# A change to a kernel

A Trainium2 kernel in Tile. Each change is traced through the code before it is run; then its result is given, and at the end why.

## The inputs

From the reference program:

~~~python
D_MODEL = 1024
BATCH = 1
SEQ = 512
DEPTH = 2
CHUNK = 64
N_A_LAYERS = DEPTH // 2
N_B_LAYERS = DEPTH - N_A_LAYERS
A_HEADS = 8
A_KEY_DIM = 128
A_VAL_DIM = D_MODEL // A_HEADS
A_FORGET_DIM = A_HEADS * A_KEY_DIM
A_IN_DIM = 2 * A_FORGET_DIM + 2 * D_MODEL
B_HEADS = 16
B_HEAD_DIM = D_MODEL // B_HEADS
B_DIM = B_HEADS * B_HEAD_DIM
B_PAST_CHUNKS = 8
B_BAND = (B_PAST_CHUNKS + 1) * CHUNK
REL_CLIP = 256
N_REL = REL_CLIP + CHUNK
FFN_DIM = -(-8 * D_MODEL // (3 * 256)) * 256
NORM_EPS = 1e-6
N_MOD = 6
MASK_VALUE = -1e30
MIN_FORGET = 1e-30
kernel_name = "yoco_hgrn2_chunk_band_attention_trunk"
_drawn_inputs = setup_inputs
def setup_inputs(seed: int = 0) -> dict:
    key = jax.random.key(seed)
    ks = jax.random.split(key, 24)
    f32 = jnp.float32
    nrm = lambda k, shape, s: jax.random.normal(k, shape, f32) * s
    D = D_MODEL
    return {
        "x": nrm(ks[0], (BATCH, SEQ, D), 1.0),
        "c": nrm(ks[1], (BATCH, D), 1.0),
        "mod_w": nrm(ks[2], (DEPTH, D, N_MOD * D), 0.5 * D ** -0.5),
        "mod_b": nrm(ks[3], (DEPTH, N_MOD * D), 0.02),
        "norm_mix": 1.0 + nrm(ks[4], (DEPTH, D), 0.02),
        "norm_ffn": 1.0 + nrm(ks[5], (DEPTH, D), 0.02),
        "ffn_w_in": nrm(ks[6], (DEPTH, D, 2 * FFN_DIM), D ** -0.5),
        "ffn_w_out": nrm(ks[7], (DEPTH, FFN_DIM, D), FFN_DIM ** -0.5),
        "a_w_in": nrm(ks[8], (N_A_LAYERS, D, A_IN_DIM), D ** -0.5),
        "a_w_out": nrm(ks[9], (N_A_LAYERS, D, D), D ** -0.5),
        "a_lb": nrm(ks[10], (N_A_LAYERS, A_FORGET_DIM), 1.0),
        "a_out_norm": 1.0 + nrm(ks[11], (N_A_LAYERS, A_VAL_DIM), 0.02),
        "kv_norm": 1.0 + nrm(ks[12], (D,), 0.02),
        "kv_mod_w": nrm(ks[13], (D, 2 * D), 0.5 * D ** -0.5),
        "kv_mod_b": nrm(ks[14], (2 * D,), 0.02),
        "kv_w": nrm(ks[15], (D, 2 * B_DIM), D ** -0.5),
        "b_w_q": nrm(ks[16], (N_B_LAYERS, D, B_DIM), D ** -0.5),
        "b_w_o": nrm(ks[17], (N_B_LAYERS, B_DIM, D), B_DIM ** -0.5),
        "b_rel_bias": nrm(ks[18], (N_B_LAYERS, N_REL, B_HEADS), 0.5),
        "final_norm": 1.0 + nrm(ks[19], (D,), 0.02),
    }
def setup_inputs(seed=0):
    import zlib
    import numpy as np
    out = dict(_drawn_inputs(seed))
    spreads = {}
    factors = {'norm_mix': 8.0,
     'norm_ffn': 6.835,
     'a_out_norm': 8.0,
     'kv_norm': 8.0,
     'kv_mod_b': 8.0,
     'b_rel_bias': 2.705,
     'final_norm': 2.838}
    for name, (base, spread) in spreads.items():
        noise = np.random.default_rng([zlib.crc32(name.encode()), seed]).standard_normal(out[name].shape)
        drawn = base * np.exp(spread * noise) if base else spread * noise
        out[name] = __import__('jax').numpy.asarray(drawn.astype(out[name].dtype))
    for name, factor in factors.items():
        out[name] = (out[name] * factor).astype(out[name].dtype)
    return out
~~~

## The kernel

This version passes the check below. Parts that the changes do not touch are left out, as marked.

~~~python
from contextlib import ExitStack
import numpy as np
import concourse.bass as bass
import concourse.tile as tile
from concourse import mybir
from concourse._compat import with_exitstack
F32 = mybir.dt.float32
F32R = mybir.dt.float32r
U8 = mybir.dt.uint8
AF = mybir.ActivationFunctionType
ALU = mybir.AluOpType
P = 128
D = 1024
S = 512
KT = D // P
NB = S // P
FF = 2816
FT = FF // P
AH = 8
BH = 16
BD = 64
NREL = 320
EPS = 1e-6
NEG = -1e30
MIN_FORGET = 1e-30
C_C = 0
C_MB = 8
C_KVB = C_MB + 96
C_NM = C_KVB + 16
C_NF = C_NM + 16
C_KVN = C_NF + 16
C_FIN = C_KVN + 8
C_LB = C_FIN + 8
C_ON = C_LB + 8
NCOL = C_ON + 1
FAST = (0, 1)
PLAIN = 4
# ... lines 38 to 46 stand in the diff
    T, A, V, G = nc.tensor, nc.scalar, nc.vector, nc.gpsimd
    cst = ctx.enter_context(tc.tile_pool(name="cst", bufs=1))
    wp = ctx.enter_context(tc.tile_pool(name="wp", bufs=3))
    sm = ctx.enter_context(tc.tile_pool(name="sm", bufs=3))
    pp = ctx.enter_context(tc.tile_pool(name="pp", bufs=8, space=bass.MemoryType.PSUM))
    def bank(name):
        return pp.tile([P, S], F32, tag="ps", name=name)
    cols = cst.tile([P, NCOL], F32, tag="cols", name="cols")
    nc.sync.dma_start(cols, d["cols"])
# ... lines 56 to 63 stand in the diff
    V.memset(mean_col, 1.0 / D)
    eps = cst.tile([P, 1], F32, tag="eps", name="eps")
    V.memset(eps, EPS)
    nhalf = cst.tile([P, 8], F32, tag="nhalf", name="nhalf")
    V.memset(nhalf, -0.5)
    lb = cst.tile([P, AH], F32, tag="lb", name="lb")
    oml = cst.tile([P, AH], F32, tag="oml", name="oml")
    lbt = sm.tile([P, AH], F32, tag="lbt", name="lbt")
    V.tensor_sub(lbt, cols[:, C_LB:C_LB + AH], cols[:, C_LB:C_LB + AH])
    lbe = sm.tile([P, AH], F32, tag="lbe", name="lbe")
    A.activation(lbe, lbt, AF.Exp)
    lbr = sm.tile([P, AH], F32, tag="lbr", name="lbr")
    V.reciprocal(lbr, lbe)
    lbs = sm.tile([P, AH], F32, tag="lbs", name="lbs")
    V.tensor_mul(lbs, lbe, lbr)
    V.tensor_sub(lb, lbs, lbs)
    V.tensor_scalar(oml, lb, -1.0, 1.0, op0=ALU.mult, op1=ALU.add)
    cact = cst.tile([P, KT], F32, tag="cact", name="cact")
    csig = sm.tile([P, KT], F32, tag="csig", name="csig")
    A.activation(csig, cols[:, C_C:C_C + KT], AF.Sigmoid)
    V.tensor_mul(cact, cols[:, C_C:C_C + KT], csig)
    def by_transfer(key):
        return key[0] in [f"f{layer}" for layer in FAST] and key[1] == PLAIN - 1
    def split(raw, nk, n, nm, tag, key):
        wh = wp.tile([P, nk, n], F32R, tag=tag + "h", name=f"{nm}_h")
        wl = wp.tile([P, nk, n], F32R, tag=tag + "l", name=f"{nm}_l")
        A.activation(wh, raw, AF.Copy)
        if by_transfer(key):
            A.activation(wl, raw, AF.Copy, scale=-1.0)
            G.dma_start(out=wl, in_=raw, accum_op=ALU.add)
        else:
            low = V.tensor_sub(wl, raw, wh)
            if key[0] in ("av", "g", "zf", "q", "ao") or key[1] == "o":
                state["mods_after"] = low
        return wh, wl
# ... lines 99 to 101 left out
    state = {"loaded": 0, "split": 0, "used": 0}
    raws = {}
    LOAD_AHEAD, SPLIT_AHEAD = 2, 1
    def load(n):
        while state["loaded"] < min(n, len(plan)):
            key, src, nk, n_ = plan[state["loaded"]]
            nm = "_".join(str(x) for x in key)
            raws[key] = wp.tile([P, nk, n_], F32, tag="raw", name=f"r_{nm}")
            nc.sync.dma_start(raws[key], src)
            state["loaded"] += 1
    def fetch(i, ahead):
        load(i + LOAD_AHEAD + 1)
        if i + ahead + 1 < len(plan) and by_transfer(plan[i + ahead + 1][0]):
            ahead += 1
        while state["split"] < min(i + ahead + 1, len(plan)) and plan[state["split"]][0][-1] not in ("c1", "c2"):
            key, _, nk, n = plan[state["split"]]
            nm = "_".join(str(x) for x in key)
            raw = raws.pop(key)
            ready[key] = split(raw, nk, n, nm, "w", key)
            if key in shifts:
                sh = shifts[key]
                pa = sm.tile([P, S], F32, tag="et", name=f"wsh_{nm}", bufs=2)[:, 0:P]
                V.tensor_scalar_mul(pa, raw[:, 0, :], sh[:, 0:1])
                for kt in range(1, nk):
                    V.scalar_tensor_tensor(pa, raw[:, kt, :], sh[:, kt:kt + 1], pa, op0=ALU.mult, op1=ALU.add)
                partial[key] = pa
            state["split"] += 1
    def weight(key, ahead=SPLIT_AHEAD):
        assert plan[state["used"]][0] == key, (plan[state["used"]][0], key)
        fetch(state["used"], ahead)
        state["used"] += 1
        return ready.pop(key)
    def take(key):
        assert plan[state["used"]][0] == key, (plan[state["used"]][0], key)
        load(state["used"] + LOAD_AHEAD + 1)
        state["used"] += 1
        state["split"] = state["used"]
        return raws.pop(key)
    def mm3(ps, w, kt, u, start, stop):
        wh, wl = w
        uh, ul = u
        T.matmul(ps, wh[:, kt, :], uh, start=start, stop=False)
        T.matmul(ps, wh[:, kt, :], ul, start=False, stop=False)
        T.matmul(ps, wl[:, kt, :], uh, start=False, stop=stop)
    def proj(key, u, res, kts=range(KT)):
        w = weight(key)
        ps = bank("_".join(str(x) for x in key))
        for kt in range(KT):
            mm3(ps, w, kt, u[kt], kt == 0, kt == KT - 1)
            if kt == KT - 1:
                res.append(ps)
            yield
    def proj_tok(key, u, res):
        pss = [bank("_".join(str(x) for x in key) + f"_{b}") for b in range(NB)]
        for kp in range(KT // 2):
            wh, wl = weight(key + (kp,))
            for k2 in range(2):
                kt = 2 * kp + k2
                uh, ul = u[kt]
                for b in range(NB):
                    c = slice(b * P, (b + 1) * P)
                    T.matmul(pss[b], uh[:, c], wh[:, k2, :], start=kt == 0, stop=False)
                    T.matmul(pss[b], uh[:, c], wl[:, k2, :], start=False, stop=False)
                    T.matmul(pss[b], ul[:, c], wh[:, k2, :], start=False, stop=kt == KT - 1)
# ... lines 166 to 168 left out
    def usplit(pool, tag, src, nm):
        uh = pool.tile([P, S], F32R, tag=tag + "h", name=nm + "h")
        ul = pool.tile([P, S], F32R, tag=tag + "l", name=nm + "l")
        A.activation(uh, src, AF.Copy)
        V.tensor_sub(ul, src, uh)
        return uh, ul
    def square_into(acc, j, nm, c=slice(0, S)):
        if j == 0:
            A.activation(acc[:, c], h[0][:, c], AF.Square)
            return
        sq = sm.tile([P, S], F32, tag="sq", name=f"{nm}_sq{j}_{c.start}", bufs=2)
        if j < KT - 1 or nm == "n0":
            A.activation(sq[:, c], h[j][:, c], AF.Square)
        else:
            V.tensor_mul(sq[:, c], h[j][:, c], h[j][:, c])
        V.tensor_add(acc[:, c], acc[:, c], sq[:, c])
    def mean_square(acc, nm, b0=0, b1=NB):
        pst = bank(f"{nm}_ss{b0}")
        for b in range(b0, b1):
            T.matmul(pst[:, b:b + 1], acc[:, b * P:(b + 1) * P], mean_col, start=True, stop=True)
        return pst
    def rstd(pst, nm, b0=0, b1=NB):
        n = b1 - b0
        ms = sm.tile([P, NB], F32, tag="ms", name=f"{nm}_ms{b0}")
        A.activation(ms[:, 0:n], pst[:, b0:b1], AF.Identity, bias=eps)
        rs = sm.tile([P, NB], F32, tag="rs", name=f"{nm}_rs{b0}")
        G.tensor_tensor(rs[:, 0:n], ms[:, 0:n], nhalf[:, 0:n], op=ALU.pow)
        return rs
    def bcast(rs, nm, b0=0, b1=NB):
        n = b1 - b0
        dg = sm.tile([P, NB, P], F32, tag="ut", name=f"{nm}_dg{b0}", bufs=2)
        rb = bank(f"{nm}_rb{b0}")
        for b in range(n):
            V.tensor_scalar_mul(dg[:, b, :], ident, rs[:, b:b + 1])
            T.matmul(rb[:, b * P:(b + 1) * P], ones, dg[:, b, :], start=True, stop=True)
        return rb[:, 0:n * P]
    def rstd_bcast(pst, nm, b0=0, b1=NB):
        return bcast(rstd(pst, nm, b0, b1), nm, b0, b1)
    def scaled(j, a, nm):
        uh = cst.tile([P, S], F32R, tag=f"uh{j}", name=f"{nm}h{j}", bufs=1)
        ul = cst.tile([P, S], F32R, tag=f"ul{j}", name=f"{nm}l{j}", bufs=1)
        state["scaled"] = A.activation(uh, h[j], AF.Identity, scale=a)
        V.scalar_tensor_tensor(ul, h[j], a, uh, op0=ALU.mult, op1=ALU.subtract)
        return uh, ul
    def early_pair(keys, us, acc, nm):
# ... lines 214 to 220 left out
        pst = mean_square(acc, nm)
        go(EARLY[0], EARLY[1])
        rb = rstd_bcast(pst, nm)
        go(EARLY[1], KT)
        pb = bank(nm + "_b")
# ... lines 226 to 229 left out
        rbs = sm.tile([P, S], F32, tag="sq", name=nm + "_rbs", bufs=2)
        A.activation(rbs, rb, AF.Copy)
        outs = []
        for i, ps in enumerate(pss):
# ... lines 234 to 237 left out
    def modulated(pool, tag, j, rb, a, sh, nm):
        t = sm.tile([P, S], F32, tag="ut", name=f"{nm}_t{j}", bufs=2)
        V.scalar_tensor_tensor(t, h[j], a, rb, op0=ALU.mult, op1=ALU.mult)
        uh = pool.tile([P, S], F32R, tag=f"{tag}h{j}", name=f"{nm}h{j}", bufs=1)
        ul = pool.tile([P, S], F32R, tag=f"{tag}l{j}", name=f"{nm}l{j}", bufs=1)
# ... lines 243 to 245 left out
    def mod_vectors(names, extra=None):
        steps = [(vectors.index(v), j) for v in names for j in range(KT)]
        ahead = 2 if extra else 1
        rows, raw = {}, None
# ... lines 250 to 258 left out
        for n, (i, j) in enumerate(steps):
            load_row(n + ahead)
            if j == 0:
                raw = sm.tile([P, KT], F32, tag="mcol", name=f"mcol{i}", bufs=2)
# ... lines 263 to 270 left out
        for _ in gen:
# ... lines 272 to 276 left out
    def residual(j, ps, g, c=slice(0, S)):
# ... lines 278 to 295 left out
            state["mods_after"] = V.scalar_tensor_tensor(los[j][e], t, sh[:, k:k + 1], his[j][:, q, :],
                                                         op0=ALU.add, op1=ALU.subtract)
# ... lines 298 to 317 left out
    def ffn(layer, z0, u, g2, side, finish):
        nm = f"f{layer}"
        fast = layer in FAST
        with tc.tile_pool(name=nm, bufs=1) as fp:
# ... lines 322 to 330 left out
            def activated(n):
                if not fast or n == FT - 1:
                    return sm.tile([P, S], F32, tag="sq", name=f"{nm}_at{n}", bufs=2)
# ... lines 334 to 341 left out
                sg = sm.tile([P, S], F32, tag="ut", name=f"{nm}_s{n}", bufs=2)
# ... lines 343 to 381 left out
            if fast:
                pss = [bank(f"{nm}_o{n}_0") for n in range(2)]
                for ci, (k0, nk) in enumerate(chunks):
                    ws = [weight((nm, "o", n, ci)) for n in range(2)]
                    for kt in range(nk):
# ... lines 387 to 389 left out
                        for w, ps in zip(ws, pss):
                            mm3(ps, w, kt, a[k], k == 0, k == FT - 1)
                    for _ in range(2):
# ... lines 393 to 396 left out
            for n in range(2 if fast else 0, KT):
                ws = []
                cuts = (slice(0, S),) if n < KT - 1 or not layer else (slice(0, CUT), slice(CUT, S))
                for c in cuts:
                    ps = bank(f"{nm}_o{n}_{c.start}")
                    for ci, (k0, nk) in enumerate(chunks):
                        if c.start == 0:
                            ws.append(weight((nm, "o", n, ci)))
                        for kt in range(nk):
# ... lines 406 to 408 left out
                            mm3(ps[:, c], ws[ci], kt, [x[:, c] for x in a[k]], k == 0, k == FT - 1)
                        for _ in range(1 + (fast and ci == 0)):
# ... lines 411 to 414 left out
    def fast_tiles(fp, nm, slot, activated, kept, side):
        H = S // 2
        ops = {}
        def halves(key, raw, n_):
            wh = wp.tile([P, n_, 4, P], F32R, tag="wh", name=f"{key}_h")
            wl = wp.tile([P, n_, 4, P], F32R, tag="wl", name=f"{key}_l")
            A.activation(wh, raw, AF.Copy)
            V.tensor_sub(wl, raw, wh)
            return [(wh[:, i], wl[:, i]) for i in range(n_)]
        def prepare(n):
            m = f"{nm}_{n}"
            c1 = take((nm, n, "c1")).rearrange("p (o j) c -> p o j c", o=2)
            c2 = take((nm, n, "c2")).rearrange("p (o j) c -> p o j c", o=2)
            x1 = fp.tile([P, 2, 4, P], F32, tag="x1", name=f"{m}_x1")
            x2 = fp.tile([P, 2, 4, P], F32, tag="x2", name=f"{m}_x2")
            b11, b21, b22, b12 = c1[:, 0], c1[:, 1], c2[:, 0], c2[:, 1]
            t2, t1, t3, t4 = x1[:, 0], x1[:, 1], x2[:, 0], x2[:, 1]
            ops[n, 1], ops[n, 2] = halves(f"{m}_w1", c1, 2)
            V.tensor_sub(t1, b12, b11)
            V.tensor_sub(t2, b22, t1)
            yield
            ops[n, 6], ops[n, 5] = halves(f"{m}_w2", x1, 2)
            V.tensor_sub(t3, b22, b12)
            V.tensor_sub(t4, b21, t2)
            yield
            ops[n, 7], ops[n, 4] = halves(f"{m}_w3", x2, 2)
            yield
            ops[n, 3], = halves(f"{m}_w4", c2[:, 0:1], 1)
            yield
        def stream():
            for n in range(PLAIN, FT):
                yield from prepare(n)
        def product(n, i, ps, s, start, stop):
            wh, wl = ops.pop((n, i))
            for j in range(4):
                uh, ul = slot(j, s)
                f = start and j == 0
                T.matmul(ps, wh[:, j, :], uh, start=f, stop=False, skip_group_check=True)
                T.matmul(ps, wh[:, j, :], ul, start=False, stop=False, skip_group_check=True)
                T.matmul(ps, wl[:, j, :], uh, start=False, stop=stop and j == 3, skip_group_check=True)
        chunks = stream()
        done = {"n": 0}
        def ahead(upto):
            while done["n"] < upto and next(chunks, chunks) is not chunks:
                done["n"] += 1
        AHEAD = 2
        for i, n in enumerate(range(PLAIN, FT)):
            at = activated(n)
            r1, r2, r3 = (bank(f"{nm}_r{q}_{n}")[:, 0:H] for q in (1, 2, 3))
            pu = sm.tile([P, 2, H], F32, tag="ut", name=f"{nm}_pu{n}", bufs=2)
            qu = sm.tile([P, 2, H], F32, tag="et", name=f"{nm}_qu{n}", bufs=2)
# ... lines 466 to 469 left out
            A.activation(p1, r1, AF.Copy)
            product(n, 5, r2, 4, True, True)
            A.activation(p5, r2, AF.Copy)
            ahead(4 * i + 2 + AHEAD)
            product(n, 6, r1, 5, False, True)
            A.activation(u2, r1, AF.Copy)
# ... lines 476 to 480 left out
            A.activation(u3, r1, AF.Copy)
            ahead(4 * i + 4 + AHEAD)
            product(n, 3, r2, 7, False, True)
            V.tensor_add(row2, u3, p5)
            V.tensor_add(row1, r2, u2)
            V.tensor_mul(row1, row1, p1)
            product(n, 4, r1, 2, False, True)
            A.activation(p5, r1, AF.Silu)
            last = V.tensor_mul(row2, row2, p5)
            kept(n, at)
            if i % 3:
                state["mods_after"] = last
                next(side, None)
        state["mods_after"] = last
        fetch(state["used"] - 1, 1)
    mods = ctx.enter_context(ExitStack())
    mp = mods.enter_context(tc.tile_pool(name="mods", bufs=2))
    crow = mp.tile([P, D], F32, tag="crow", name="crow", bufs=1)
    mix = ctx.enter_context(ExitStack())
    hp = mix.enter_context(tc.tile_pool(name="hgrn", bufs=1))
# ... lines 501 to 527 stand in the diff
        mw = mrow.pop((j, v))
# ... lines 529 to 573 stand in the diff
        qq, f = early.get(p) or (hp.tile([P, 2, 2, S], F32, tag="qq", name=f"qq{p}", bufs=2),
                                 hp.tile([P, 2, S], F32, tag="f", name=f"f{p}", bufs=2))
        ks = hp.tile([P, 2, S], F32, tag="ks", name=f"ks{p}", bufs=2)
        sqs = []
        for e in range(2):
            hd = 2 * p + e
            sq = hp.tile([P, S], F32, tag="sgq", name=f"sgq{hd}", bufs=2)
            sqs.append(sq)
            if hd < 3:
                zf, q = f[:, e, :], qq[:, 0, e, :]
                bz, nbz, bq = (fb[:, r, c:c + 1] for r, c in ((0, 2 * hd), (1, 2 * hd), (0, 2 * hd + 1)))
                A.activation(sq, q, AF.Sigmoid, bias=bq)
                A.activation(ks[:, e, :], zf, AF.Sigmoid, scale=-1.0, bias=nbz)
                A.activation(f[:, e, :], zf, AF.Sigmoid, bias=bz)
            else:
                zf, q = zs[hd]
                A.activation(sq, q, AF.Sigmoid)
                A.activation(f[:, e, :], zf, AF.Sigmoid)
                A.activation(ks[:, e, :], zf, AF.Sigmoid, scale=-1.0)
        for e in range(2):
            hd = 2 * p + e
            if hd < 3:
                V.scalar_tensor_tensor(qq[:, 0, e, :], qq[:, 0, e, :], fb[:, 0, 2 * hd + 1:2 * hd + 2], sqs[e],
                                       op0=ALU.add, op1=ALU.mult)
            else:
                V.tensor_mul(qq[:, 0, e, :], zs[hd][1], sqs[e])
            if p:
                A.activation(f[:, e, :], f[:, e, :], AF.Identity, scale=oml[:, hd:hd + 1], bias=lb[:, hd:hd + 1])
                A.activation(ks[:, e, :], ks[:, e, :], AF.Identity, scale=oml[:, hd:hd + 1])
            else:
                V.tensor_scalar(f[:, e, :], f[:, e, :], oml[:, hd:hd + 1], lb[:, hd:hd + 1],
                                op0=ALU.mult, op1=ALU.add)
                V.tensor_scalar_mul(ks[:, e, :], ks[:, e, :], oml[:, hd:hd + 1])
        V.tensor_scalar_max(f, f, MIN_FORGET)
        V.tensor_mul(qq[:, 1], qq[:, 0], f)
        return qq, ks, f
    def core(p, qq, ks, f):
        qp = qq[:, 1]
        af = hp.tile([P, 2 * NB, 32], F32, tag="af", name=f"af{p}", bufs=1)
        G.memset(af, 0.0)
        mflat = af.rearrange("p n c -> p (n c)")
        def totals(hh, t):
            n = S // hh
            t2 = t.rearrange("p (n c) -> p n c", c=2)
            tn = hp.tile([P, n], F32, tag=f"t{hh}", name=f"t{p}_{hh}", bufs=1)
            V.tensor_mul(tn, t2[:, :, 0], t2[:, :, 1])
            return tn
        def advance(hh, t):
# ... lines 622 to 624 left out
            kv = ks.rearrange("p e (n c) -> p (e n) c", c=2 * hh)[:, :, 0:hh]
            V.tensor_mul(qv, qv, t2[:, :, 0:1].to_broadcast([P, n, hh]))
            state["mods_after"] = V.tensor_mul(kv, kv, t2[:, :, 1:2].to_broadcast([P, n, hh]))
        t = f.rearrange("p e s -> p (e s)")
        ps = bank(f"fine{p}_0")
        pv = ps.rearrange("p (n l c) -> p n l c", l=2, c=32)
        for b in range(NB):
            for e in range(2):
                for j in range(4):
                    c = b * P + 32 * j
                    T.matmul(pv[32 * j:32 * j + 32, e * NB + b, :, :], ks[:, e, c:c + 32], qq[:, :, e, c:c + 32],
                             start=True, stop=True)
        advance(1, t)
        t = totals(1, t)
        for l in range(2):
            V.copy_predicated(af, masks[:, l, :].rearrange("p (n c) -> p n c", c=32), pv[:, :, l, :])
        yield
        for l, hh in ((2, 2), (3, 4), (4, 8), (5, 16)):
            ps = bank(f"fine{p}_{hh}")
            for b in range(NB):
                for e in range(2):
                    for j in range(4):
                        c = b * P + 32 * j
                        o = (e * NB + b) * 32
                        T.matmul(ps[32 * j:32 * j + 32, o:o + 32], ks[:, e, c:c + 32], qp[:, e, c:c + 32],
                                 start=True, stop=True)
            advance(hh, t)
            t = totals(hh, t)
            V.copy_predicated(mflat, masks[:, l, :], ps[:, 0:256])
# ... lines 654 to 682 stand in the diff
        for e in range(2):
            for m in range(2):
                o = (2 * e + m) * P
                T.matmul(ps[:, o:o + P], ks[:, e, 256 * m:256 * m + P], qp[:, e, 256 * m + P:256 * m + 256],
                         start=True, stop=True)
        advance(128, t)
        A.activation(a128.rearrange("p e m c -> p (e m c)"), ps, AF.Copy)
        yield
        a256 = hp.tile([P, 2, 2, 256], F32, tag="a256", name=f"a256_{p}", bufs=1)
        for e in range(2):
            ps = bank(f"l256_{p}_{e}")
            for b in range(2):
                T.matmul(ps[:, 256 * b:256 * b + 256], ks[:, e, P * b:P * b + P], qp[:, e, 256:512],
                         start=True, stop=True)
            A.activation(a256[:, e].rearrange("p b c -> p (b c)"), ps, AF.Copy)
        yield
        ss = hp.tile([P, 2 * NB], F32, tag="oss", name=f"oss{p}", bufs=2)
        pso = []
        for e in range(2):
            hd = 2 * p + e
            po = bank(f"o{hd}")
            pso.append(po)
            vs = [vt[0][:, b, hd * P:(hd + 1) * P] for b in range(NB)]
            for j in range(NB):
                parts = [(ad[:, e, j, :], vs[j])]
                if j % 2:
                    parts.append((a128[:, e, j // 2, :], vs[j - 1]))
                if j >= 2:
                    parts += [(a256[:, e, b, (j - 2) * P:(j - 1) * P], vs[b]) for b in range(2)]
                for i, (l, r) in enumerate(parts):
                    T.matmul(po[:, j * P:(j + 1) * P], l, r, start=i == 0, stop=i == len(parts) - 1)
            for j in range(NB):
                sq = hp.tile([P, P], F32, tag="osq", name=f"osq{hd}_{j}", bufs=2)
                A.activation(sq, po[:, j * P:(j + 1) * P], AF.Square,
                             accum_out=ss[:, e * NB + j:e * NB + j + 1])
        ms = hp.tile([P, 2 * NB], F32, tag="oms", name=f"oms{p}", bufs=2)
        V.tensor_scalar(ms, ss, 1.0 / P, EPS, op0=ALU.mult, op1=ALU.add)
        rs = hp.tile([P, 2 * NB], F32, tag="ors", name=f"ors{p}", bufs=2)
        G.tensor_tensor(rs, ms, nhalf, op=ALU.pow)
        yield
        oes = []
        for e in range(2):
            hd = 2 * p + e
            oe = sm.tile([P, NB, P], F32, tag="et", name=f"oe{hd}", bufs=2)
            V.tensor_mul(oe, pso[e].rearrange("p (j c) -> p j c", c=P),
                         rs[:, e * NB:(e + 1) * NB].rearrange("p (j c) -> p j c", c=1).to_broadcast([P, NB, P]))
            oes.append(oe)
        yield
        yield
        for e in range(2):
            hd = 2 * p + e
            tp = bank(f"ot{hd}")
            for j in range(NB):
                T.transpose(tp[:, j * P:(j + 1) * P], oes[e][:, j, :], ident)
            A.activation(on[hd], tp, AF.Copy)
        yield
    CORE_STEPS = 13
    def gated(hd, sg):
        V.scalar_tensor_tensor(on[hd], on[hd], cols[:, C_ON:C_ON + 1], sg, op0=ALU.mult, op1=ALU.mult)
    def ysplit(hd):
        if hd % 4 == 0:
            ybuf["q"] = hp.tile([P, 4, S], F32R, tag="qq", name=f"yq{hd}", bufs=2)
# ... lines 745 to 747 left out
        else:
            t = hp.tile([P, 2, S], F32R, tag="ks" if hd % 4 == 2 else "f", name=f"yt{hd}", bufs=2)
            yh, yl = t[:, 0, :], t[:, 1, :]
        A.activation(yh, on[hd], AF.Copy)
        V.tensor_sub(yl, on[hd], yh)
        y.append((yh, yl))
# ... lines 754 to 758 left out
    def value_half(x):
        pss = []
        yield from proj_tok(("av", x), u, pss)
        if not x:
            vt.append(hp.tile([P, NB, D], F32, tag="vt", name="vt"))
        for b in range(NB):
            A.activation(vt[0][:, b, x * S:(x + 1) * S], pss[b], AF.Copy)
    vt = []
    def output_gate(hd):
        res = []
        yield from proj(("g", hd), u, res)
        sg = hp.tile([P, S], F32, tag="sgq", name=f"sgg{hd}", bufs=2)
# ... lines 771 to 773 left out
        else:
            late.append((hd, sg))
        yield
    def filler():
        yield from value_half(0)
        zs = {}
        for p, hds in ((1, (3,)), (2, (4, 5)), (3, (6, 7))):
            if p == 2:
                yield from value_half(1)
            for hd in GATES[p]:
                yield from output_gate(hd)
            for hd in hds:
                zs[hd] = []
                yield from proj(("zf", hd), u, zs[hd])
                yield from proj(("q", hd), u, zs[hd])
            gate[p] = gates(p, zs)
            yield
        for hd in range(4):
            if hd in GATES[4]:
                yield from output_gate(hd)
            ysplit(hd)
        for hd in range(4, AH):
            yield from output_gate(hd)
    late = []
    side = mod_vectors(("g1", "sc2", "sh2", "g2"), hp)
# ... lines 799 to 808 stand in the diff
            if next(fill, fill) is fill:
                pos = 1 << 30
                return
            pos += 1
# ... lines 813 to 909 stand in the diff
        start, end = pos, ends[p]
        for i, _ in enumerate(core(p, *gate[p])):
            push(start + -(-(end - start) * (i + 1) * 8 // (CORE_STEPS * 7)))
        push(end + 9)
    push(1 << 29)
    for hd in (4, 5):
        ysplit(hd)
    drain(side)
    part = []
    for n in range(2):
        w, ps = weight(("ao", n)), bank(f"ao_{n}")
        part.append((w, ps))
        for kt in range(KT - 2):
            mm3(ps, w, kt, y[kt], kt == 0, False)
    for hd, sg in late:
        gated(hd, sg)
        ysplit(hd)
    acc = sm.tile([P, S], F32, tag="nacc", name="acc1", bufs=1)
    a_f = gain_scale(C_NF, mod["sc2"], "a_f0")
    shifts[("f0", 0, 0)] = shifts[("f0", 0, 1)] = mod["sh2"]
    us = []
    for n in range(KT):
        if n < len(part):
            w, ps = part[n]
            for kt in (KT - 2, KT - 1):
                mm3(ps, w, kt, y[kt], False, kt == KT - 1)
# ... lines 936 to 940 left out
        square_into(acc, n, "n1")
        us.append(scaled(n, a_f[:, n:n + 1], "us1"))
    z0, rb = early_pair((("f0", 0, 0), ("f0", 0, 1)), us, acc, "n1")
    mix.close()
    if 0 in FAST:
        u = rb, a_f, mod["sh2"]
    else:
        u = [modulated(up, "u", j, rb, a_f[:, j:j + 1], mod["sh2"][:, j:j + 1], "u1") for j in range(KT)]
        state["mods_after"] = state["modulated"]
    acc = sm.tile([P, S], F32, tag="nacc", name="acc2", bufs=1)
    us = []
    a_kv = cst.tile([P, KT], F32, tag="a_kv", name="a_kv")
    def finish(n, c):
        if n == 0:
            V.scalar_tensor_tensor(a_kv, mod["sck"], 1.0, cols[:, C_KVN:C_KVN + KT], op0=ALU.add, op1=ALU.mult)
        square_into(acc, n, "n2")
        us.append(scaled(n, a_kv[:, n:n + 1], "us2"))
    shifts[("k", 0)] = shifts[("k", 1)] = mod["shk"]
    with tc.tile_pool(name="mx", bufs=1) as mx:
        ffn(0, z0, u, mod["g2"], mod_vectors(("sck", "shk", "sc1b", "sh1b", "g1b"), mx), finish)
    a_q = gain_scale(C_NM + KT, mod["sc1b"], "a_q")
    z0, rb = early_pair((("k", 0), ("k", 1)), us, acc, "n2")
    ukv = [modulated(up, "u", j, rb, a_kv[:, j:j + 1], mod["shk"][:, j:j + 1], "ukv") for j in range(KT)]
    with tc.tile_pool(name="attn", bufs=1) as ap:
        uq = [modulated(ap, "uq", j, rb, a_q[:, j:j + 1], mod["sh1b"][:, j:j + 1], "uq") for j in range(KT)]
        vtb = ap.tile([P, NB, D], F32, tag="vtb", name="vtb")
# ... lines 967 to 973 left out
        zero = sm.tile([P, S], F32, tag="sq", name="zero", bufs=2)
        G.memset(zero, 0.0)
        klow = [[ap.tile([P, S], F32R, tag=f"kl{i}{e}", name=f"kl{i}{e}") for e in range(2)] for i in range(2)]
        for i in range(2):
            A.activation(klow[i][0][Q2], zero[Q2], AF.Copy)
            A.activation(klow[i][1][Q1], zero[Q1], AF.Copy)
        def qk(p):
            res = []
            if p < 2:
                pk = z0[p][0]
                A.activation(pk, pk, AF.Identity, bias=z0[p][1])
# ... lines 985 to 994 left out
            A.activation(ka[Q1], pk[Q1], AF.Copy)
            A.activation(kb[Q2], pk[Q2], AF.Copy)
            A.activation(ka[Q2], pk[Q1], AF.Copy)
            A.activation(kb[Q1], pk[Q2], AF.Copy)
# ... lines 999 to 1005 left out
            A.activation(ta[Q1], pq[Q1], AF.Copy, scale=sc)
            A.activation(tb[Q2], pq[Q2], AF.Copy, scale=sc)
            V.scalar_tensor_tensor(ta[Q2], pq[Q1], sc, ta[Q1], op0=ALU.mult, op1=ALU.subtract)
            V.scalar_tensor_tensor(tb[Q1], pq[Q2], sc, tb[Q2], op0=ALU.mult, op1=ALU.subtract)
            heads[2 * p] = (ta, ka, kla)
            heads[2 * p + 1] = (tb, kb, klb)
        def bvalue_half(x):
            pss = []
            yield from proj_tok(("bv", x), ukv, pss)
            for b in range(NB):
                A.activation(vtb[:, b, x * S:(x + 1) * S], pss[b], AF.Copy)
        def scores(hd, i):
            tq, kk, kl = heads[hd]
            n = P * (i + 1)
            nm = f"{hd}_{i}"
            ps = bank("s" + nm)
            c = slice(i * P, (i + 1) * P)
            T.matmul(ps[:, 0:n], tq[:, c], kk[:, 0:n], start=True, stop=False)
            T.matmul(ps[:, 0:n], tq[:, c], kl[:, 0:n], start=False, stop=True)
            s = sm.tile([P, S], F32, tag=("sq", "ut")[i % 2], name="sb" + nm, bufs=2)
            st = ap.tile([P, 4], F32, tag="st", name="st" + nm, bufs=4)
            V.tensor_tensor_reduce(s[:, 0:n], ps[:, 0:n], wb[hd % NWB][:, S - n:S], scale=1.0, scalar=-3e38,
                                   op0=ALU.add, op1=ALU.max, accum_out=st[:, 0:1])
# ... lines 1029 to 1031 left out
            state["mods_after"] = V.tensor_scalar_mul(s[:, 0:n], s[:, 0:n], st[:, 3:4])
# ... lines 1033 to 1064 left out
        def osplit(j, src):
            uh = ap.tile([P, S], F32R, tag=f"uqh{j}", name=f"oh{j}", bufs=1)
            ul = ap.tile([P, S], F32R, tag=f"uql{j}", name=f"ol{j}", bufs=1)
# ... lines 1068 to 1091 left out
        live = {}
# ... lines 1093 to 1117 left out
        acc = sm.tile([P, S], F32, tag="nacc", name="acc3", bufs=1)
# ... lines 1119 to 1136 left out
        z0, rb = early_pair((("f1", 0, 0), ("f1", 0, 1)), us, acc, "n3")
# ... lines 1138 to 1141 left out
    acc = sm.tile([P, S], F32, tag="nacc", name="acc4", bufs=1)
# ... lines 1143 to 1149 left out
    def finish(n, c):
# ... lines 1151 to 1160 left out
        def write():
            rb = bcast(got["rs"], "n4", 0, CUT // P)
            per = 4
            for j in range(0, KT, per):
                yo = wp.tile([P, per, CUT], F32, tag="raw", name=f"yo{j}")
# ... lines 1166 to 1170 left out
    def last_tokens():
# ... lines 1172 to 1175 left out
        pst = bank("n4_ss_last")
# ... lines 1177 to 1187 left out
        rs = sm.tile([P, NB], F32, tag="rs", name="n4_rs")
        G.tensor_tensor(rs[:, 0:nb], m2[:, 0:nb], nhalf[:, 0:nb], op=ALU.pow)
        for b in range(nb):
            yo = wp.tile([P, D], F32, tag="raw", name=f"yt{b}")
# ... lines 1192 to 1195 left out
def weight_plan(d):
# ... lines 1197 to 1199 left out
        for kp in range(KT // 2):
            plan.append((key + (kp,), src[kp], 2, S))
    def ffn(layer):
# ... lines 1203 to 1208 left out
        first = 2 if layer in FAST else 0
# ... lines 1210 to 1247 left out
def _layout(i):
# ... lines 1249 to 1282 left out
    for hh in FINE:
# ... lines 1284 to 1287 left out
        ms.append(np.tile(m, (4, 1)))
# ... lines 1289 to 1307 left out
~~~

## The check

Each version is built for the chip and then run in the instruction-level simulator with its race detector on. The run must end, and the outputs must be finite and agree with the reference within bounds. A version can fail by a data race, a semaphore race, a deadlock, NaN or inf, wrong values, a read of memory that it has not written, or a refusal by the build. The simulator fills memory that was never written with NaN and refuses most reads of bytes that still belong to an earlier tile. Tile gives a tile its slot at its first write; tiles of one tag take their slots in the order in which the code first writes them, while other ready work may be reordered; a deadlock over slots is found when the kernel is built.

## Change 1, to the kernel above

~~~diff
--- before.py
+++ after.py
@@ -38,9 +38,9 @@
 CUT, WRITE_AT = 256, 11
 FINE = (0, 1, 2, 4, 8, 16)
 V1_AFTER, CREDIT, RATES = 1, 3.0, (3.5, 16, 2.0, 56, 1.5)
-KEEP = 3
+KEEP = 5
 EARLY = (3, 5)
-GATES = {1: (), 2: (0,), 3: (1, 2), 4: (3,)}
+GATES = {1: (), 2: (), 3: (0, 1), 4: (2, 3)}
 @with_exitstack
 def trunk(ctx: ExitStack, tc: tile.TileContext, d, out):
     nc = tc.nc
@@ -56,8 +56,6 @@
     ident = cst.tile([P, P], F32, tag="ident", name="ident")
     nc.sync.dma_start(ident, d["ident"])
     h = [cst.tile([P, S], F32, tag=f"h{j}", name=f"h{j}") for j in range(KT)]
-    for j in range(KT):
-        nc.sync.dma_start(h[j], d["xT"][j * P:(j + 1) * P, :])
     ones = cst.tile([P, P], F32, tag="ones", name="ones")
     V.memset(ones, 1.0)
     mean_col = cst.tile([P, 1], F32, tag="mean", name="mean")
@@ -501,27 +499,20 @@
     up = cst
     acc = sm.tile([P, S], F32, tag="nacc", name="acc0", bufs=1)
     first = [bank(f"first{i}") for i in range(6)]
-    NDEF, FB_AT = 6, 6
-    fall = hp.tile([P, 5, 6, P], F32, tag="vt", name="fall")
-    fraw, mrow, wfs, u, us_t = {}, {}, {}, {}, {}
+    fraw, mrow, wfs, u = {}, {}, {}, {}
     def load_mod(j, v):
         if v and j < 4:
             mrow[j, v] = hp.tile([P, D], F32, tag=("ks", "f")[j % 2], name=f"mrow{v}_{j}", bufs=2)
         elif v and j in (4, 6):
             t = hp.tile([P, 2, D], F32, tag="qq", name=f"mrow{v}_{j}", bufs=2)
-            mrow[j, 1], mrow[(5, 1) if j == 4 else (6, 0)] = t[:, 0, :], t[:, 1, :]
-        elif j == 7 or not v and j in (3, 5):
-            mrow[j, v] = mp.tile([P, D], F32, tag="mraw", name=f"mrow{v}_{j}", bufs=2)
-        elif not v and j < NDEF:
-            mrow[j, v] = hp.tile([P, D], F32, tag="f" if j == 1 else "ks", name=f"mrow{v}_{j}", bufs=2)
+            mrow[j, 1], mrow[j + 1, 1] = t[:, 0, :], t[:, 1, :]
+        elif not v:
+            pool, tag = ((hp, "mraw2"), (mp, "mraw"), (hp, "ks"))[(0, 0, 1, 1, 2, 2, 0, 0)[j]]
+            mrow[j, v] = pool.tile([P, D], F32, tag=tag, name=f"mrow{v}_{j}", bufs=2)
         nc.sync.dma_start(mrow[j, v], d["modw"][v, j])
     def load_first(j):
-        if j < 5:
-            fraw[j] = fall[:, j]
-        elif j == 5:
-            fraw[j] = hp.tile([P, 6, P], F32, tag="a256", name=f"first_r{j}")
-        else:
-            fraw[j] = wp.tile([P, 6, P], F32, tag="raw", name=f"first_r{j}")
+        tag = ("on0", "on1", "on2", "a256", "fr4", "fr5", "fr6", "on3")[j]
+        fraw[j] = hp.tile([P, 6, P], F32, tag=tag, name=f"first_r{j}")
         nc.sync.dma_start(fraw[j], d["a_first"][j])
     def mod_entry(j, v):
         raw = sm.tile([P, 1], F32, tag=f"m{v}", name=f"m{v}_{j}", bufs=4)
@@ -529,45 +520,39 @@
         V.scalar_tensor_tensor(mw, mw, 1.0, crow, op0=ALU.mult, op1=ALU.mult, accum_out=raw)
         r = sm.tile([P, 1], F32, tag=f"a{v}", name=f"a{v}_{j}", bufs=KT)
         if v:
-            V.scalar_tensor_tensor(r, raw, cols[:, C_NM + j:C_NM + j + 1], gb[:, j:j + 1], op0=ALU.mult, op1=ALU.add)
+            A.activation(r, raw, AF.Identity, scale=cols[:, C_NM + j:C_NM + j + 1], bias=gb[:, j:j + 1])
         else:
-            V.tensor_add(r, raw, cols[:, C_MB + j:C_MB + j + 1])
+            A.activation(r, raw, AF.Identity, bias=cols[:, C_MB + j:C_MB + j + 1])
         return r
     def high(j):
         wfs[j] = [wp.tile([P, 6, P], F32R, tag="w" + x, name=f"first{j}_{x}") for x in "hl"]
         A.activation(wfs[j][0], fraw[j], AF.Copy)
     def low(j):
         V.tensor_sub(wfs[j][1], fraw[j], wfs[j][0])
-    def prepare(j, a):
-        if j:
-            high(j)
-        if j < NDEF:
-            t = hp.tile([P, S], F32, tag=f"on{j}", name=f"u0_t{j}")
-            us_t[j] = t
-        else:
-            t = sm.tile([P, S], F32, tag="ut", name=f"u0_t{j}", bufs=2)
-        V.scalar_tensor_tensor(t, h[j], a, rb, op0=ALU.mult, op1=ALU.mult)
-        if j < NDEF:
-            uh = up.tile([P, S], F32R, tag=f"uh{j}", name=f"u00h{j}", bufs=1)
-            ul = up.tile([P, S], F32R, tag=f"ul{j}", name=f"u00l{j}", bufs=1)
-            A.activation(uh, t, AF.Copy)
-            if j:
-                low(j)
-            V.tensor_sub(ul, t, uh)
-            u[j] = (uh, ul)
-        else:
-            sh = mod_entry(j, 0)
-            low(j)
-            shifted(j, t, sh)
-    def shifted(j, t, sh):
+    def unnormed(j, a):
+        uh = up.tile([P, S], F32R, tag=f"uh{j}", name=f"u00h{j}", bufs=1)
+        ul = up.tile([P, S], F32R, tag=f"ul{j}", name=f"u00l{j}", bufs=1)
+        A.activation(uh, h[j], AF.Copy, scale=a)
+        low(j)
+        V.scalar_tensor_tensor(ul, h[j], a, uh, op0=ALU.mult, op1=ALU.subtract)
+        u[j] = (uh, ul)
+    def normed(j, a, sh):
+        t = sm.tile([P, S], F32, tag="ut", name=f"u0_t{j}", bufs=2)
+        V.scalar_tensor_tensor(t, h[j], a, rbs, op0=ALU.mult, op1=ALU.mult)
         uh = up.tile([P, S], F32R, tag=f"uh{j}", name=f"u0h{j}", bufs=1)
         ul = up.tile([P, S], F32R, tag=f"ul{j}", name=f"u0l{j}", bufs=1)
         A.activation(uh, t, AF.Identity, bias=sh)
         V.scalar_tensor_tensor(ul, t, sh, uh, op0=ALU.add, op1=ALU.subtract)
         u[j] = (uh, ul)
     def first_mm(j):
-        for i in range(6):
-            mm3(first[i], wfs[j], i, u[j], j == 0, j == KT - 1)
+        if j:
+            for i in range(6):
+                mm3(first[i], wfs[j], i, u[j], False, j == KT - 1)
+            return
+        (wh, wl), (uh, ul) = wfs[0], u[0]
+        for w, x in ((wh, uh), (wh, ul), (wl, uh)):
+            for i in range(6):
+                T.matmul(first[i], w[:, i, :], x, start=w is wh and x is uh, stop=False)
     vectors = ("sh1", "sc1", "g1", "sc2", "sh2", "g2", "sh1b", "sc1b", "g1b", "sh2b", "sc2b", "g2b", "shk", "sck")
     mod = {v: cst.tile([P, KT], F32, tag=f"mod_{v}", name=f"mod_{v}") for v in vectors[2:]}
     def gates(p, zs):
@@ -654,29 +639,31 @@
             yield
         adv = ad.rearrange("p e b c -> p (e b) c")
         ps = bank(f"l32_{p}")
-        pv = ps[:, 0:256].rearrange("p (n c) -> p n c", c=32)
-        for e in range(2):
-            for m in range(8):
-                r = 64 * (m % 2)
-                T.matmul(pv[r:r + 32, e * NB + m // 2, :], ks[:, e, 64 * m:64 * m + 32],
+        pv = ps[:, 0:128].rearrange("p (n c) -> p n c", c=32)
+        for m in range(8):
+            for e in range(2):
+                r = 64 * (m % 2) + 32 * e
+                T.matmul(pv[r:r + 32, m // 2, :], ks[:, e, 64 * m:64 * m + 32],
                          qp[:, e, 64 * m + 32:64 * m + 64], start=True, stop=True)
         advance(32, t)
         t = totals(32, t)
         for j in range(4):
             r = slice(32 * j, 32 * j + 32)
             A.activation(adv[r, :, r], af[r, :, :], AF.Copy)
-        for r in (0, 64):
-            A.activation(adv[r:r + 32, :, r + 32:r + 64], pv[r:r + 32], AF.Copy)
+        for e in range(2):
+            for r in (0, 64):
+                A.activation(ad[r:r + 32, e, :, r + 32:r + 64], pv[r + 32 * e:r + 32 * e + 32], AF.Copy)
         yield
         ps = bank(f"l64_{p}")
-        pv = ps.rearrange("p (n c) -> p n c", c=64)
-        for e in range(2):
-            for m in range(4):
-                T.matmul(pv[0:64, e * NB + m, :], ks[:, e, P * m:P * m + 64],
+        pv = ps[:, 0:256].rearrange("p (n c) -> p n c", c=64)
+        for m in range(4):
+            for e in range(2):
+                T.matmul(pv[64 * e:64 * e + 64, m, :], ks[:, e, P * m:P * m + 64],
                          qp[:, e, P * m + 64:P * m + P], start=True, stop=True)
         advance(64, t)
         t = totals(64, t)
-        A.activation(adv[0:64, :, 64:P], pv[0:64], AF.Copy)
+        for e in range(2):
+            A.activation(ad[0:64, e, :, 64:P], pv[64 * e:64 * e + 64], AF.Copy)
         yield
         ps = bank(f"l128_{p}")
         a128 = hp.tile([P, 2, 2, P], F32, tag="a128", name=f"a128_{p}", bufs=1)
@@ -799,10 +786,7 @@
     MODS_FROM = 55
     fill = filler()
     pos = 0
-    ends = [81]
-    for p in (2, 3):
-        ends.append(ends[-1] + 33 + 9 * len(GATES[p]))
-    ends.append(219)
+    ends = [88, 129, 174, 219]
     def push(upto):
         nonlocal pos
         while pos < upto:
@@ -813,97 +797,106 @@
             if pos >= MODS_FROM and pos % 5 == 0:
                 next(side, None)
     with tc.manual_schedule():
-        for j in range(KT):
-            load_mod(j, 1)
-            if j >= NDEF:
-                load_mod(j, 0)
-            load_first(j)
-        load_mod(0, 0)
+        dcs = hp.tile([P, KT, P], F32, tag="on3", name="dc")
         pcs = []
         for r in range(2):
-            dc = hp.tile([P, NB, P], F32, tag=f"on{6 + r}", name=f"dc{r}")
+            dc = dcs[:, NB * r:NB * r + NB, :]
             pcs.append(bank(f"crow{r}"))
             for k in range(NB):
                 V.tensor_scalar_mul(dc[:, k, :], ident, cact[:, NB * r + k:NB * r + k + 1])
                 T.matmul(pcs[r][:, k * P:(k + 1) * P], ones, dc[:, k, :], start=True, stop=True)
+        for j in range(KT):
+            load_mod(j, 1) if (j, 1) not in mrow else nc.sync.dma_start(mrow[j, 1], d["modw"][1, j])
+            nc.sync.dma_start(h[j], d["xT"][j * P:(j + 1) * P, :])
+            load_first(j)
+        for k in range(3):
+            load_mod(k, 0)
+        load(1)
         gb = cst.tile([P, KT], F32, tag="gb", name="gb")
         V.scalar_tensor_tensor(gb, cols[:, C_MB + 8:C_MB + 16], 1.0, cols[:, C_NM:C_NM + KT], op0=ALU.add, op1=ALU.mult)
+        for _ in range(KEEP):
+            T.matmul(first[0][:, 0:256], ones, dcs[:, 0:2, :].rearrange("p k c -> p (k c)"), start=True, stop=True)
+        A.activation(crow[:, 0:S], pcs[0], AF.Copy)
+        A.activation(crow[:, S:S + 256], pcs[1][:, 0:256], AF.Copy)
+        V.tensor_copy(crow[:, S + 256:D], pcs[1][:, 256:S])
+        a1 = []
         for j in range(KT):
-            T.matmul(first[0][:, 0:256], ones, h[j][:, 0:256], start=True, stop=True)
-            square_into(acc, j, "n0")
-        for r in range(2):
-            A.activation(crow[:, r * S:(r + 1) * S], pcs[r], AF.Copy)
-        pst = mean_square(acc, "n0")
-        a0 = mod_entry(0, 1)
-        high(0)
-        for _ in range(KEEP):
-            T.matmul(first[0][:, 0:256], ones, h[0][:, 0:256], start=True, stop=True)
-        rs = rstd(pst, "n0")
-        low(0)
-        rb = bcast(rs, "n0")
-        prepare(0, a0)
-        for j in range(KT):
-            if j + 1 < KT:
-                prepare(j + 1, mod_entry(j + 1, 1))
-            if j == 1:
-                load_mod(1, 0)
-                load_mod(2, 0)
-                load(1)
-                load_mod(3, 0)
+            high(j)
+            a1.append(mod_entry(j, 1))
+            unnormed(j, a1[j])
             if j < KT - 1:
-                first_mm(j)
-        pa = hp.tile([P, 6, P], F32, tag="ad", name="first_pa")
-        shs = {0: mod_entry(0, 0)}
-        def complete(k):
-            if k + 1 < NDEF:
-                shs[k + 1] = mod_entry(k + 1, 0)
-            shifted(k, us_t[k], shs[k])
-        def shift_sums(k):
-            if k:
-                V.scalar_tensor_tensor(pa, fraw[k], shs[k], pa, op0=ALU.mult, op1=ALU.add)
-            else:
-                V.tensor_scalar_mul(pa, fraw[0], shs[0])
+                square_into(acc, j, "n0")
+            if j == KT - 2:
+                square_into(acc, j + 1, "n0")
+            if j:
+                first_mm(j - 1)
+            if j == KT - 1:
+                pst = mean_square(acc, "n0")
+                shs = [mod_entry(0, 0)]
+                rs = rstd(pst, "n0")
+        first_mm(KT - 1)
+        rbs = hp.tile([P, S], F32, tag="rbs", name="rbs")
+        shs.append(mod_entry(1, 0))
+        A.activation(rbs, bcast(rs, "n0"), AF.Copy)
+        for k in (2, 3):
+            load_mod(k + 1, 0)
+            shs.append(mod_entry(k, 0))
+        fetch(0, 0)
         early = {p: (hp.tile([P, 2, 2, S], F32, tag="qq", name=f"qq{p}", bufs=2),
                      hp.tile([P, 2, S], F32, tag="f", name=f"f{p}", bufs=2)) for p in range(2)}
         def evacuate(i):
             hd = i // 2
             A.activation(early[hd // 2][1][:, hd % 2, :] if i % 2 == 0 else early[hd // 2][0][:, 0, hd % 2, :],
                          first[i], AF.Copy)
+        def complete(k):
+            if k + 1 == len(shs) and k + 1 < KT:
+                load_mod(k + 1, 0) if (k + 1, 0) not in mrow else None
+                shs.append(mod_entry(k + 1, 0))
+            normed(k, a1[k], shs[k])
+        pa = hp.tile([P, 6, P], F32, tag="ad", name="first_pa")
+        def shift_sums(k):
+            if k:
+                V.scalar_tensor_tensor(pa, fraw[k], shs[k], pa, op0=ALU.mult, op1=ALU.add)
+            else:
+                V.tensor_scalar_mul(pa, fraw[0], shs[0])
+        def renorm(p, n):
+            b = rbs.rearrange("p (o s) -> p o s", o=1).to_broadcast([P, n, S])
+            for t in (early[p][1][:, 0:n, :], early[p][0][:, 0, 0:n, :]):
+                V.tensor_mul(t, t, b)
         complete(0)
-        fetch(0, 0)
-        first_mm(KT - 1)
+        evacuate(0)
+        evacuate(1)
         complete(1)
-        for i in range(4):
+        for i in range(2, 6):
             evacuate(i)
+        for kp in range(KT // 2):
+            push(8 * kp + 1)
+            for k in (2 * kp + 2, 2 * kp + 3):
+                if k < KT:
+                    complete(k)
+            push(8 * kp + 8)
         for k in range(KT):
-            push(4 * k + 1)
-            if k == 0:
-                evacuate(4)
-                evacuate(5)
-            if 1 < k + 2 < NDEF:
-                complete(k + 2)
-                if k + 4 < NDEF:
-                    load_mod(k + 4, 0)
-            if k < NDEF:
-                shift_sums(k)
-            if k == FB_AT:
-                pb = bank("first_b")
-                for i in range(6):
-                    T.matmul(pb[:, i:i + 1], pa[:, i, :], ones[:, 0:1], start=True, stop=True)
-                fb = cst.tile([P, 2, 6], F32, tag="fb", name="fb")
-                V.tensor_copy(fb[:, 0, :], pb[:, 0:6])
-                state["mods_after"] = V.tensor_scalar_mul(fb[:, 1, :], pb[:, 0:6], -1.0)
-            push(4 * k + 4)
+            shift_sums(k)
+            push(33 + 2 * k)
+        renorm(0, 2)
+        pb = bank("first_b")
+        for i in range(6):
+            T.matmul(pb[:, i:i + 1], pa[:, i, :], ones[:, 0:1], start=True, stop=True)
+        fb = cst.tile([P, 2, 6], F32, tag="fb", name="fb")
+        V.tensor_copy(fb[:, 0, :], pb[:, 0:6])
+        state["mods_after"] = V.tensor_scalar_mul(fb[:, 1, :], pb[:, 0:6], -1.0)
         fetch(state["used"], SPLIT_AHEAD)
         gate[0] = gates(0, None)
-        push(44)
+        renorm(1, 1)
         u = [u[j] for j in range(KT)]
+        push(56)
     masks = hp.tile([P, len(FINE), 256], U8, tag="masks", name="masks")
     mraw = hp.tile([P, len(FINE), 32], F32, tag="mraw", name="mraw")
     nc.sync.dma_start(mraw, d["masks"])
     G.tensor_copy(masks.rearrange("p l (n c) -> p l n c", c=32),
                   mraw.rearrange("p l (n c) -> p l n c", n=1).to_broadcast([P, len(FINE), 8, 32]))
-    on = [hp.tile([P, S], F32, tag=f"on{i}", name=f"on{i}") for i in range(AH)]
+    ons = [hp.tile([P, 2, S], F32, tag=f"on{i}", name=f"on{i}") for i in range(AH // 2)]
+    on = [ons[i // 2][:, i % 2, :] for i in range(AH)]
     ad = hp.tile([P, 2, NB, P], F32, tag="ad", name="ad")
     G.memset(ad, 0.0)
     for p in range(4):
~~~

### Trace

1. Hunks in order.
   - Constants: `KEEP` 3 to 5, `GATES` redistributed.
   - The early `h[j]` loads are removed; they move into the manual block.
   - Preparation: `fall` (tag `vt`) goes. `load_mod` uses hp tag `mraw2` (bufs 2), mp `mraw` and hp `ks`. `load_first` uses `on0..on3`, `a256`, `fr4`, `fr5`, `fr6`. `mod_entry` finishes on ScalarE. `unnormed`/`normed` replace `prepare`/`shifted`. `first_mm(0)` is reordered.
   - Core: l32 and l64 PSUM layouts fold head `e` into partitions.
   - `ends` becomes literal.
   - Manual block: `dcs` (tag `on3`), new `rbs` (hp), `renorm`, moved pushes.
   - `on` becomes four `[P, 2, S]` tiles.

2. Row loads. For v=1, j=0..3 take `ks`,`f`,`ks`,`f`. At j=4 one `qq` tile supplies (4,1) and (5,1); at j=5 the key exists, so only the DMA is issued. j=6 and 7 behave alike. For v=0, j=0,1 use `mraw2`, 2,3 `mraw`, 4,5 `ks`, 6,7 `mraw2` again. In the manual block (0..2,0) are loaded first, then (3,0) and (4,0) by `for k in (2, 3): load_mod(k + 1, 0)`. `shs` then has four entries. `complete(3)` finds (4,0) in `mrow` and appends; `complete(4)` loads (5,0); `complete(6)` loads (7,0); `complete(7)` stops at `k + 1 < KT`. Every key exists before its `mrow.pop`.

3. Does the `on3` reuse deadlock? `load_first(7)` writes an `on3` tile while the KEEP matmuls, later in the code, still read `dcs[:, 0:2, :]`. The sync queue therefore waits for TensorE. Those matmuls need only `dcs`, `ones` and `first[0]`, and `dcs` needs `ident` and `cact`, whose loads come earlier on that queue. No edge returns to `first_r7`. The old block also issued a third `ks` write, `load_mod(0, 0)`, before `a0 = mod_entry(0, 1)` in the code, so code order across engines does not block a slot by itself. No cycle.

4. PSUM banks: `first` takes six and `pcs` two, which makes eight. `pst` and the broadcast bank come after the `pcs` readers. `crow` is copied from `pcs[1]` by ScalarE and VectorE. The Trainium skill's PSUM page says two engines reading one bank × quadrant collide; Tile serializes same-bank pairs within one tensor, so these two are ordered. All six `first` banks are evacuated before the first `push(1)`, which asks for four banks.

5. Algebra of the late normalization. `unnormed` gives hi + lo of `h*a`, so each bank holds W·(h·a). `renorm` multiplies by `rbs`, a per-token factor along the free axis: `early[p][1][:, 0:n, :]` is `[P, n, S]` and `b` is `[P, n, S]`. `renorm(0, 2)` precedes `gates(0, None)`; `renorm(1, 1)` covers head 2. Columns 0..5 are the zf/q pairs of heads 0..2, matching `evacuate`. The shift term remains in `fb`, formed from all eight `shift_sums`, where the old code kept six. The old code folded shifts of j≥6 into `u`; the new one folds none, so summing eight is right.

6. `first_mm(0)`: `start` holds only when `w is wh and x is uh`, which is the first pass over six separate banks. Later triples use start=False. The KEEP writes in `first[0][:,0:256]` are overwritten by that start.

7. l32: output start is 64·(m%2)+32·e, one of 0, 32, 64, 96, with slot m//2. First trip m=0,e=0 uses partitions 0–31; m=3,e=1 uses 96–127, slot 1; m=7,e=1 uses 96–127, slot 3. The read `pv[r + 32 * e:...]` is `[32, 4, 32]`, the target `ad[r:r+32, e, :, r+32:r+64]` is `[32, 4, 32]`. l64: `[64, 4, 64]` on both sides. The contraction has 128 rows, so there is one row tile and no row-tile collision. Values match the old placement.

8. `on`: eight 2 KiB tags become four 4 KiB tags, so 16,384 bytes either way. `fraw` at 3,072 bytes fits in each, and in `a256` (4,096).

9. Does hp still fit? New tags are `fr4`, `fr5`, `fr6` at 6·128·4 = 3,072 each (9,216) and `rbs` 2,048; `mraw2` with bufs=2 takes at least 8,192 in the new version. The limit for trn2, by the Trainium skill's SBUF page, is 224 KiB less 16 KiB of descriptor scratch, about 208 KiB = 212,992 bytes. Tags hold bufs × largest tile for the pool's life, so the printed ones can be summed.

10. cst: `h` 16,384; `uh`/`ul` 16·2,048 = 32,768; `cols` 708; `ident` and `ones` 1,024; small columns about 900. About 51,780.
    wp: `raw`, `wh`, `wl`, each 3·4,096 = 36,864.
    sm: `et`, `ut`, `sq` each 4,096, `nacc` 2,048, small tiles about 1,400. About 15,750.
    mp: `crow` 4,096 and `mraw` 8,192 = 12,288.
    Subtotal about 116,680.

11. hp with the old tags: `qq` 16,384, `f` 8,192, `ks` 8,192, `sgq` 4,096, `af` 1,024, `vt` 16,384, `on` 16,384, `ad` 4,096, `a128` 2,048, `a256` 4,096, `masks` 1,536, `mraw` 768, `osq` 1,024, three small 192, `t1..t64` 2,048+1,024+512+256+128+64+32 = 4,064. Sum 88,480.
    Old total without `mraw2`: about 205,160, within the limit. Lines that may use an extra row buffer in hp are left out; one 4,096-byte buffer would make 209,256, still within.

12. New hp: 88,480 + 9,216 + 2,048 + 8,192 = 107,936. With the subtotal: about 224,616, over 212,992 by about 11,600 bytes. Could a removed tag offset this? `fall` shared `vt`, whose 16,384 remains for the value tile; `us_t` shared `on`; nothing else left hp. Could pools overlap? cst, wp, sm and `mods` are all still open while `hgrn` is open, and `mix.close()` comes only after the first `early_pair`. Small-tile estimates would have to be wrong by more than 11 KB, while they total under 4 KB. The one reservation is that 224,616 is below the physical 229,376, so the refusal depends on the descriptor scratch being reserved; `G.dma_start(... accum_op=ALU.add)` does use that path.

13. Weighing. Steps 2 to 8 close: keys, banks, slot order and arithmetic agree. The space sum is the fault, independent of schedule and met while pools are laid out, before anything runs. The forecast is a build refusal for lack of SBUF. If the reservation were smaller, the riskiest access would be `first_r7` in `on3`, closed by the release of `dcs` after the KEEP matmuls.

Verdict before the run: the build refuses it (chance of passing: 33 in 100).

### Result

The version passed the check.

## Why change 1 passed

A near version deadlocked:

~~~text
DeadlockException: Deadlock detected!
Tile af1_1388 (needed by I-1389, InstMemset from kernel.py::598) is waiting for a slot of tag 'af' of pool 'hgrn' (bufs=1); all of that tag's slots are held by af0_889.
Tile dc_177 (needed by I-179, InstTensorScalarPtr from kernel.py::813) is waiting for a slot of tag 'on3' of pool 'hgrn' (bufs=1); all of that tag's slots are held by first_r7_167.
Tile mrow0_4_503 (needed by I-504, InstDMACopy from kernel.py::512) is waiting for a slot of tag 'ks' of pool 'hgrn' (bufs=2); all of that tag's slots are held by mrow1_0_131, mrow1_2_141.
If the tiles on a line above must be live at the same time, raise bufs= for their tag or give some of them another tag.
[cut]
~~~

From that version to this one:

~~~diff
--- before.py
+++ after.py
@@ -41,5 +41,5 @@
 KEEP = 5
 EARLY = (3, 5)
-GATES = {1: (), 2: (0,), 3: (1, 2), 4: (3,)}
+GATES = {1: (), 2: (), 3: (0, 1), 4: (2, 3)}
 @with_exitstack
 def trunk(ctx: ExitStack, tc: tile.TileContext, d, out):
@@ -798,4 +798,12 @@
                 next(side, None)
     with tc.manual_schedule():
+        dcs = hp.tile([P, KT, P], F32, tag="on3", name="dc")
+        pcs = []
+        for r in range(2):
+            dc = dcs[:, NB * r:NB * r + NB, :]
+            pcs.append(bank(f"crow{r}"))
+            for k in range(NB):
+                V.tensor_scalar_mul(dc[:, k, :], ident, cact[:, NB * r + k:NB * r + k + 1])
+                T.matmul(pcs[r][:, k * P:(k + 1) * P], ones, dc[:, k, :], start=True, stop=True)
         for j in range(KT):
             load_mod(j, 1) if (j, 1) not in mrow else nc.sync.dma_start(mrow[j, 1], d["modw"][1, j])
@@ -805,12 +813,4 @@
             load_mod(k, 0)
         load(1)
-        pcs = []
-        dcs = hp.tile([P, KT, P], F32, tag="on3", name="dc")
-        for r in range(2):
-            dc = dcs[:, NB * r:NB * r + NB, :]
-            pcs.append(bank(f"crow{r}"))
-            for k in range(NB):
-                V.tensor_scalar_mul(dc[:, k, :], ident, cact[:, NB * r + k:NB * r + k + 1])
-                T.matmul(pcs[r][:, k * P:(k + 1) * P], ones, dc[:, k, :], start=True, stop=True)
         gb = cst.tile([P, KT], F32, tag="gb", name="gb")
         V.scalar_tensor_tensor(gb, cols[:, C_MB + 8:C_MB + 16], 1.0, cols[:, C_NM:C_NM + KT], op0=ALU.add, op1=ALU.mult)
~~~

The place most easily broken is tag `on3` of pool `hgrn`, which has one slot and three users: `dcs`, `first_r7` and, much later, `ons[3]`; the first two decide here. The deciding rule, given by the check's text, is that tiles of one tag get their slots in code order of first write.

In the near version the loop calling `load_first(j)` preceded the `dcs` writes, so `first_r7` took the slot. Its last reader is `shift_sums(7)`, and before that come `high(7)` and `low(7)`. `shift_sums(7)` needs `shs[7]` from `mod_entry`, which multiplies by `crow`; `crow` is copied from `pcs`, which the matmuls make from `dc`. So `dc_177` waited on `first_r7_167`, as the message says. Its line for `mrow0_4_503`, held by `mrow1_0_131` and `mrow1_2_141`, is likely a consequence: those rows are freed by `mod_entry`, which needs `crow`. The `af` line is likely a further consequence.

In this version the `dcs` block stands before the loop. `first_r7` waits only for the `pcs` matmuls and the `KEEP` matmuls, which need `dcs`, `ones` and `first[0]`. The loads queued behind `first_r7` feed none of these. The `GATES` lines do not touch this cycle.

On a chip. No chip run of this version is shown, and a pass in the simulator leaves that open.

The trace in hindsight. Steps 12 and 13 went wrong, on the limit set in step 9: "about 224,616, over 212,992 by about 11,600 bytes". The printed addends recount to the same totals, but the limit was taken as certain. The Trainium skill's SBUF page gives 224 KiB active and about 208 KiB usable; the build accepted the version, so the sum and that limit disagree with the run. The likely reading is that the build did not charge the 16 KiB scratch as assumed, or that some tags were placed differently; no run shows which. The sum lies under 229,376, which step 12 itself noted as its reservation and which step 13 kept only as an aside while forecasting a refusal.

Counting `mraw2` wholly as growth was also unchecked: the printed `mod_vectors(..., hp)` call passes hp as `extra`. That bears on the old total, which may have held such a buffer already; the new total is the same either way.

Step 3 was right: it closed the `on3` reuse with the correct edges. It did not state that the order of the two first writes decides, nor that the reverse order would deadlock. The fault that was forecast, a build refusal for lack of SBUF, did not occur.

To carry over. When a change puts two tiles on one single-slot tag, check that the one first written can be released without anything computed from the other. A hand-made space sum that falls between the usable and the active size of SBUF is not a certain refusal.
